# A change to a kernel

A Trainium2 kernel in Tile. Each change is traced through the code before it is run; then its result is given, and at the end why.

## The inputs

From the reference program:

~~~python
D_MODEL = 1024
BATCH = 1
SEQ = 512
DEPTH = 1
GRID_W = 64
CTX_LEN = 256
GLA_HEADS = 4
GLA_DK = 64
GLA_DV = 128
GLA_WIDTH = GLA_HEADS * GLA_DV
GATE_RANK = 16
GATE_NORMALIZER = 16.0
CHUNK = 64
POOL_WINDOWS = (2, 4, 8, 16)
POOL_GROUP = 128
POOL_WIDTH = POOL_GROUP * len(POOL_WINDOWS)
MIX_WIDTH = GLA_WIDTH + POOL_WIDTH
Q_COLS = GLA_HEADS * GLA_DK
K_COLS = GLA_HEADS * GLA_DK
V_COLS = GLA_WIDTH
G_COLS = GLA_WIDTH
A_COLS = 2 * GATE_RANK
P_COLS = POOL_WIDTH
OFF_K = Q_COLS
OFF_V = OFF_K + K_COLS
OFF_G = OFF_V + V_COLS
OFF_A = OFF_G + G_COLS
OFF_P = OFF_A + A_COLS
IN_COLS = OFF_P + P_COLS
N_GROUPS = 4
EXPERTS_PER_GROUP = 8
N_EXPERTS = N_GROUPS * EXPERTS_PER_GROUP
TOP_K_INNER = 2
D_EXPERT = 256
EPS = 1e-6
DEPTH_2 = 2
N_A_LAYERS = DEPTH_2 // 2
N_B_LAYERS = DEPTH_2 - N_A_LAYERS
GDN_HEADS = 8
GDN_DK = 128
GDN_DV = 128
GDN_KDIM = GDN_HEADS * GDN_DK
GDN_VDIM = GDN_HEADS * GDN_DV
QKV_DIM = 2 * GDN_KDIM + GDN_VDIM
CONV_WIDTH = 4
SB_HEADS = 8
def setup_inputs(seed=0):
    out = dict(first_inputs(seed))
    for name, value in second_inputs(seed + 1).items():
        if name != "x":
            out[name + "_2"] = value
    return out
def setup_inputs(seed=0):
    import zlib
    import numpy as np
    out = dict(_drawn_inputs(seed))
    spreads = {}
    factors = {'attn_norm_2': 5.377,
     'ffn_norm_2': 5.193,
     'gdn_o_gain_2': 8.0,
     'kv_norm_2': 23.134,
     'k_gain_2': 22.888,
     'sb_q_gain_2': 26.708}
    for name, (base, spread) in spreads.items():
        noise = np.random.default_rng([zlib.crc32(name.encode()), seed]).standard_normal(out[name].shape)
        drawn = base * np.exp(spread * noise) if base else spread * noise
        out[name] = __import__('jax').numpy.asarray(drawn.astype(out[name].dtype))
    for name, factor in factors.items():
        out[name] = (out[name] * factor).astype(out[name].dtype)
    return out
~~~

## The kernel

This version passes the check below. Parts that the changes do not touch are left out, as marked.

~~~python
from contextlib import ExitStack, contextmanager
from itertools import chain
import numpy as np
import concourse.bacc as bacc
import concourse.bass as bass
import concourse.tile as tile
from concourse import mybir
from concourse._compat import with_exitstack
from concourse.bass_utils import run_bass_kernel_spmd
F = mybir.dt.float32
FR = mybir.dt.float32r
I32 = mybir.dt.int32
# ... lines 13 to 16 left out
P = 128
# ... lines 18 to 39 left out
    same = (i // 64) == (j // 64)
# ... lines 41 to 85 left out
        s.tiles, s.rings = {}, {}
# ... lines 87 to 135 left out
class Engine:
    def __init__(s, K, name, eng):
        s.K, s.name, s.eng = K, name, eng
        s.t = 0.0
        s.window, s.busy, s.slow = 1, 0.0, 2
# ... lines 141 to 161 left out
    def paced(s, start, dt, share):
        W = 4096 / 1200.0
        while start >= s.window * W:
            s.slow = (1 if s.busy > 0.97 * W else 2) if s.slow == 2 else (2 if s.busy < 0.4 * W else 1)
            s.busy = 0.0
# ... lines 167 to 169 left out
        while b > s.window * W:
            s.busy += (s.window * W - a) * share
            a = s.window * W
            s.slow = (1 if s.busy > 0.97 * W else 2) if s.slow == 2 else (2 if s.busy < 0.4 * W else 1)
            s.busy = 0.0
            s.window += 1
        s.busy += (b - a) * share
# ... lines 177 to 216 left out
        s.tensor, s.vector = Engine(K, "PE", nc.tensor), Engine(K, "DVE", nc.vector)
# ... lines 218 to 228 left out
        s.held = {}
# ... lines 230 to 318 left out
                t, own = s.pool.tile([P, 2, 2048], F, name="slot", tag="slot", bufs=SLOTS), True
# ... lines 320 to 336 left out
class Kern:
# ... lines 338 to 343 left out
    def __init__(s, ctx, tc, A, out, dbg=None):
# ... lines 345 to 347 left out
        s.lanes = {"A": [], "I": [], "B": [], "J": [], "C": [], "V": [], "W": [], "X": []}
# ... lines 349 to 357 left out
    def add(s, gen, lane="A", at=None):
# ... lines 359 to 395 left out
        for lane in s.lanes:
# ... lines 397 to 406 left out
    def drain(s, lane=None, left=0):
# ... lines 408 to 428 left out
        mm(ps, ah, bh, start=first, stop=False, skip_group_check=True)
        mm(ps, ah, bl, start=False, stop=False, skip_group_check=True)
        mm(ps, al, bh, start=False, stop=last, skip_group_check=True)
    def fm_pair(s, key, parts, evict, ks=None, beside=None):
# ... lines 433 to 435 left out
        pss = [[s.la_tile(lane="B") if i else s.mm_tile() for m in range(2)] for i, q in enumerate(parts)]
        for c in range(0, len(ks), kt):
            wh, wl = s.ws.next(key)
            for (xh, xl, n), pp in zip(parts, pss):
                for m in range(2):
# ... lines 441 to 448 left out
                    for _ in range(2 if len(ks) == kt else 1):
                        if next(beside, s) is not s:
                            s.tick()
        for _ in beside:
# ... lines 453 to 455 left out
    def la_tile(s, shape=None, lane="A", i=None):
        if lane == "B":
            if i is None:
                i = s.turn = 1 - s.turn
            lane = f"B{i}"
        return s.pp.tile(shape or [P, 512], F, name="l" + lane, tag="l" + lane, bufs=2 if lane == "A" else 1)
    def setup(s):
        nc, tc, ctx = s.nc, s.tc, s.ctx
        s.cp = ctx.enter_context(tc.tile_pool(name="consts", bufs=1))
        s.wp = ctx.enter_context(tc.tile_pool(name="weights", bufs=1))
        s.ap_ = ctx.enter_context(tc.tile_pool(name="acts", bufs=1))
        s.tp = ctx.enter_context(tc.tile_pool(name="temps", bufs=2))
# ... lines 468 to 565 left out
    def prologue(s):
# ... lines 567 to 572 left out
        s.ones = s.cp.tile([P, P], F, name="ones")
        s.eps = s.cp.tile([P, 1], F, name="eps")
        nc.gpsimd.memset(s.ones, 1.0)
# ... lines 576 to 600 left out
        ps = s.la_tile()
# ... lines 602 to 611 left out
    def ada_gen(s, j, ps):
        nc = s.nc
        for c in range(4):
            w, _ = s.ws.next(f"ada{j}")
# ... lines 616 to 621 left out
    def ada_steps(s, j):
        ps = s.la_tile() if j == 3 else s.mm_tile()
# ... lines 624 to 629 left out
    def columns_gen(s, j, ms):
        nc = s.nc
        p2 = s.la_tile([P, 8, 2], "C")
# ... lines 633 to 684 left out
    def raw_gen(s):
        nc = s.nc
        for k in range(KT):
            ps = s.la_tile()
# ... lines 689 to 710 left out
    def context_gen(s, ch, cl):
        nc = s.nc
        for k in range(KT):
            ps = s.la_tile()
# ... lines 715 to 729 left out
    def pool_gen(s, pool):
# ... lines 731 to 733 left out
        for g in range(4):
# ... lines 735 to 748 left out
            ps = s.la_tile()
# ... lines 750 to 763 left out
            ps = s.la_tile()
# ... lines 765 to 777 left out
    def gla(s, pool):
        nc = s.nc
        V, S, G, PE = nc.vector, nc.scalar, nc.gpsimd, nc.tensor
        N = T + NCTX
# ... lines 782 to 787 left out
        def gates(m, d, lane):
            z, zc = s.la_tile(lane=lane), s.la_tile(lane=lane)
# ... lines 790 to 794 left out
            e, L, B = (pool.tile([P, N], F, name=n, tag=n + lane, bufs=1) for n in ("ge", "gl", "gb"))
# ... lines 796 to 798 left out
            dk[m, d] = e, L, B, pool.tile([P, 8], F, name="gdec", tag="gdec" + lane, bufs=1)
            done.add((m, f"z{d}"))
            yield
        def decays(m, d):
            e, L, B, dec = dk[m, d]
# ... lines 804 to 808 left out
            V.tensor_tensor_scan(out=r_(B[:, :T]), data0=s.gmask, data1=r_(L[:, :T]),
                                 initial=0.0, op0=OP.mult, op1=OP.add)
            V.tensor_tensor_scan(out=r_(B[:, T:]), data0=s.ones[:, 0:1].to_broadcast([P, NCTX]),
                                 data1=r_(L[:, T:]), initial=0.0, op0=OP.mult, op1=OP.add)
            B3 = B[:, :T].rearrange("p (n c) -> p n c", c=64)
# ... lines 814 to 816 left out
            tot = B[:, N - 1:N] if d == 0 else B[:, T:T + 1]
            V.tensor_scalar(out=e[:, T:], in0=B[:, T:], scalar1=tot, scalar2=-1.0,
# ... lines 819 to 822 left out
            S.activation(L[:, :T], B[:, :T], AF.Exp, scale=1.0 / 16)
            S.activation(B[:, :T], B[:, :T], AF.Exp, scale=-1.0 / 16)
# ... lines 825 to 830 left out
        def direction(m, d, lane):
            yield from wait((m, f"e{d}"))
            ps = lambda: s.la_tile(lane=lane)
            e, L, B, dec = dk[m, d]
# ... lines 835 to 845 left out
            with s.aside():
                V.scalar_tensor_tensor(out=q_, in0=L[:, :T], scalar=0.125, in1=s.qT[:, m],
                                       op0=OP.mult, op1=OP.mult)
                G.tensor_tensor(out=k_, in0=B[:, :T], in1=s.kT[:, m], op=OP.mult)
# ... lines 850 to 877 left out
        def head(m, i, lane):
# ... lines 879 to 882 left out
            ps = lambda: s.la_tile(lane=lane)
# ... lines 884 to 918 left out
        def normed(h, sq):
            pr = s.la_tile(lane="C")
            PE.matmul(pr, s.ones, sq, start=True, stop=True)
            yield
            R = s.tp.tile([P, 512], F, name="gR", tag="nsq", bufs=2)
# ... lines 924 to 937 left out
        for x, lane in enumerate("AB"):
            s.add(gates(0, x, lane), lane)
        s.until(lambda: (0, "z0") in done and (0, "z1") in done)
        for x, lane in enumerate("AB"):
# ... lines 942 to 945 left out
    def block1(s):
# ... lines 947 to 981 left out
        def columns(v, vT, r):
            ps = s.la_tile()
# ... lines 984 to 986 left out
        def ksplit_tok(key, parts, evict):
            tiles = [(xh, xl, t) for xh, xl, n in parts for t in range(n)]
            pss = [(s.mm_tile() if i < 3 else s.la_tile(lane="CBB"[i - 3])) for i in range(len(tiles))]
# ... lines 990 to 1004 left out
        for i, _ in enumerate(s.ada_steps(0)):
# ... lines 1006 to 1008 left out
        for i, _ in enumerate(s.ada_steps(1)):
            s.tick()
            if i == 1:
                s.drain("C")
                for k in range(2):
                    s.feature(k, hh, hl, s.la_tile())
        pss = [s.mm_tile(), s.mm_tile(), s.la_tile(lane="B"), s.la_tile(lane="B")]
        for c in range(4):
            wh, wl = s.ws.next("pp")
            steps = s.ada_steps(c + 2) if c < 2 else iter(())
            for i in range(8):
# ... lines 1020 to 1028 left out
                if c < 3 and i in (2, 5):
                    if i == 2:
                        s.drain("C")
                    s.feature(2 * c + 2 + i // 4, hh, hl, s.la_tile())
            for _ in steps:
# ... lines 1034 to 1120 left out
        s.pairs = Pairs(nc, pm, A["w_e_in"], A["w_e_out"])
        s.pairs.room = SLOTS - 1
        s.pairs.load()
        nc.scalar.tables(AF.Ln)
        s.router_begin()
        for j in range(4):
            out(j, 1)
        s.n2 = st
        s.dump("x1T", s.xT)
    def router_begin(s):
        V, PE = s.nc.vector, s.nc.tensor
        g2 = s.g2 = s.route.tile([P, KT], F, name="g2")
        V.scalar_tensor_tensor(out=g2, in0=s.modT[:, 32:40, 0], scalar=1.0, in1=s.vcol("norm2_g", 0, 8),
                               op0=OP.add, op1=OP.mult)
        V.scalar_tensor_tensor(out=s.g2P, in0=s.modP[:, 1], scalar=1.0, in1=s.g2P, op0=OP.add, op1=OP.mult)
        s.wrg = s.route.tile([P, KT, 36], F, name="wrg")
        V.tensor_tensor(out=s.wrg, in0=s.wr, in1=g2[:, :, None].to_broadcast([P, KT, 36]), op=OP.mult)
        s.x1d = s.dram.tile([T, D], F, name="x1d")
        s.lgp = s.la_tile([P, 5, 36], "C")
        for k in range(KT):
            PE.matmul(s.lgp[:, 4], s.mod(3, k).to_broadcast([P, P]), s.wr[:, k], start=k == 0, stop=k == KT - 1,
                      skip_group_check=True)
    def router_gen(s, k):
        for t in range(4):
            s.nc.tensor.matmul(s.lgp[:, t], s.xT[:, k, t * P:(t + 1) * P], s.wrg[:, k], start=False,
                               stop=k == KT - 1, skip_group_check=True)
        yield
    def rows_gen(s, k, rows):
        ps = s.la_tile([P, 4, P])
        for t in range(4):
            s.nc.tensor.transpose(ps[:, t], s.xT[:, k, t * P:(t + 1) * P], s.ident)
        yield
        s.nc.scalar.activation(rows[:, :, k * P:(k + 1) * P], ps, AF.Copy)
        if k % 4 == 3:
            c = slice((k - 3) * P, (k + 1) * P)
            s.nc.scalar.dma_start(out=s.x1d[:, c].rearrange("(t p) f -> p t f", p=P), in_=rows[:, :, c])
        yield
    def moe(s):
        nc, A = s.nc, s.A
        V, S, G, PE = nc.vector, nc.scalar, nc.gpsimd, nc.tensor
        tt, stt, ts_ = V.tensor_tensor, V.scalar_tensor_tensor, V.tensor_scalar
        outer = s.moe_stack
        pm = s.pm
        s.pairs.extra.append(s.ap_.tile([P, 2, 2048], F, name="slot0", tag="ah"))
        s.pairs.load()
        acc = s.n2["acc"]
        s.drain()
        p2 = s.la_tile([P, 4, 2])
        for t in range(4):
            PE.matmul(p2[:, t], acc[:, t * P:(t + 1) * P], s.ones[:, 0:2], start=True, stop=True,
                      skip_group_check=True)
        def sm(name, shape, dt=F):
            return pm.tile([P] + shape, dt, name=name)
        al = s.ap_.tile([P, 4, D], F, name="moex", tag="al")
        xw = [al[:, i].rearrange("p (k c) -> p k c", k=KT) for i in range(2)]
        xg2 = sm("xg2", [2, D])
        xg = [al[:, 2], al[:, 3], xg2[:, 0], xg2[:, 1]]
        lsr = s.tp.tile([P, 2, P], FR, name="lsr", tag="R", bufs=2)
        G.tensor_copy(lsr[:, 0], s.c[:, C_US:C_US + P])
        G.tensor_copy(lsr[:, 1], s.ones)
        iota = sm("iota", [T])
        for t in range(4):
            G.tensor_scalar(out=iota[:, t * P:(t + 1) * P], in0=s.c[:, C_IOTA:C_IOTA + P], scalar1=128.0 * t,
                            scalar2=None, op0=OP.add)
        G.memset(xg2, 0.0)
        G.memset(al[:, 2:4], 0.0)
        def gate_gen():
            last = None
            for j in (10, 11):
                ps = s.mm_tile()
                for _ in s.ada_gen(j, ps):
                    yield
                    if last:
                        next(last)
                        last = None
                        yield
                ms = s.tp.tile([P, 256], F, name="ms", tag="hF", bufs=2)
                S.activation(ms, ps[:, 0:256], AF.Copy)
                yield
                last = s.columns_gen(j, ms)
# ... lines 1201 to 1209 stand in the diff
        tt(out=lg, in0=s.lgp[:, 0:4], in1=Rt[:, :, None].to_broadcast([P, 4, 36]), op=OP.mult)
        tt(out=lg, in0=lg, in1=s.lgp[:, 4:5].to_broadcast([P, 4, 36]), op=OP.add)
        def first_max(x, n, off, name):
            mx = sm(name + "m", [4])
            V.tensor_reduce(out=mx, in_=x, axis=AX.X, op=OP.max)
            key = sm(name + "k", [4, n])
            tt(out=key, in0=x, in1=mx[:, :, None].to_broadcast([P, 4, n]), op=OP.is_ge)
            tt(out=key, in0=key, in1=s.c[:, None, off:off + n].to_broadcast([P, 4, n]), op=OP.mult)
            km = sm(name + "q", [4])
            V.tensor_reduce(out=km, in_=key, axis=AX.X, op=OP.max)
            tt(out=key, in0=key, in1=km[:, :, None].to_broadcast([P, 4, n]), op=OP.is_equal)
            return key, mx
        oh, gm = first_max(lg[:, :, 0:4], 4, C_MISC + 8, "gr")
        ge = sm("gexp", [4, 4])
        pr = sm("lepr", [4, 4, 8])
        tt(out=pr, in0=lg[:, :, 4:36].rearrange("p t (g e) -> p t g e", g=4),
           in1=oh[:, :, :, None].to_broadcast([P, 4, 4, 8]), op=OP.mult)
        le = sm("le", [4, 8])
        V.tensor_reduce(out=le, in_=pr.rearrange("p t g e -> p t e g"), axis=AX.X, op=OP.add)
        o1, m1 = first_max(le, 8, C_MISC, "e1")
        stt(out=le, in0=o1, scalar=-1e30, in1=le, op0=OP.mult, op1=OP.add)
        o2, m2 = first_max(le, 8, C_MISC, "e2")
        M = sm("M", [2, 4, 2, 8, 2])
        onehot = lambda e, i, o: [
            e.tensor_tensor(out=M[:, i, :, h, :, m], in0=oh[:, :, g:g + 1].to_broadcast([P, 4, 8]), in1=o, op=OP.mult)
            for g, (h, m) in enumerate(((0, 0), (1, 1), (1, 0), (0, 1)))]
        onehot(G, 0, o1)
        onehot(V, 1, o2)
        Mf = M.rearrange("p i t h e m -> p i t (h e m)")
        sel = sm("sel", [4, NE], FR)
        tt(out=sel, in0=Mf[:, 0], in1=Mf[:, 1], op=OP.add)
        e2 = sm("e2x", [4])
        tt(out=e2, in0=m2, in1=m1, op=OP.subtract)
        tt(out=ge, in0=lg[:, :, 0:4], in1=gm[:, :, None].to_broadcast([P, 4, 4]), op=OP.subtract)
        S.activation(e2, e2, AF.Exp)
        S.activation(ge, ge, AF.Exp)
        rp, pc = s.la_tile([P, 4, NE]), s.la_tile([P, NE])
        for n in range(4):
            PE.matmul(rp[:, n:], lsr[:, min(n, 1)], sel[:, 0:4 - n], start=n == 0, stop=n == 3, skip_group_check=True)
        for t in range(4):
            PE.matmul(pc, lsr[:, 1], sel[:, t], start=t == 0, stop=t == 3)
        go(2)
        den, gp, gates = sm("den", [4]), sm("gp", [4]), sm("gates", [2, 4])
        ts_(out=den, in0=e2, scalar1=1.0, scalar2=None, op0=OP.add)
        V.tensor_reduce(out=gp, in_=ge, axis=AX.X, op=OP.add)
        tt(out=den, in0=den, in1=gp, op=OP.mult)
        V.reciprocal(gates[:, 0], den)
        tt(out=gates[:, 1], in0=gates[:, 0], in1=e2, op=OP.mult)
        place0, step = sm("place0", [4]), sm("step", [4])
        tt(out=step, in0=oh[:, :, 1], in1=oh[:, :, 3], op=OP.add)
        ts_(out=place0, in0=step, scalar1=-32.0, scalar2=64.0, op0=OP.mult, op1=OP.add)
        ts_(out=step, in0=place0, scalar1=-2.0, scalar2=None, op0=OP.mult)
        cnt, more, cap = sm("cnt", [NE]), sm("more", [NP]), sm("cap", [NP, 2])
        moi = sm("moi", [NP], I32)
        ts_(out=more, in0=pc.rearrange("p (q m) -> p q m", m=2)[:, :, 1], scalar1=32.0, scalar2=None, op0=OP.is_gt)
        ts_(out=cap[:, :, 0], in0=more, scalar1=-32.0, scalar2=96.0, op0=OP.mult, op1=OP.add)
        ts_(out=cap[:, :, 1], in0=more, scalar1=32.0, scalar2=32.0, op0=OP.mult, op1=OP.add)
        capf = cap.rearrange("p q m -> p (q m)")
        tok1, Rh, Rl = sm("tok1", [4]), sm("Rh", [4], FR), sm("Rl", [4], FR)
        gh, gl = sm("gh", [2, 4], FR), sm("gl", [2, 4], FR)
        G.tensor_scalar(out=tok1, in0=s.c[:, C_TOK:C_TOK + 4], scalar1=1.0, scalar2=None, op0=OP.add)
        vals, Mq = sm("vals", [2, 4, 5, NP], FR), sm("Mq", [2, 4, NP])
        halves = lambda x, xh, xl: (G.tensor_copy(xh, x),
                                    G.tensor_tensor(out=xl, in0=x, in1=xh.bitcast(F), op=OP.subtract))
        entry = lambda i, n, x: G.tensor_tensor(out=vals[:, i, :, n], in0=Mq[:, i],
                                                in1=x[:, :, None].to_broadcast([P, 4, NP]), op=OP.mult)
        halves(Rt, Rh, Rl)
        for i in range(2):
            x = M[:, i].rearrange("p t h e m -> p t (h e) m")
            G.tensor_tensor(out=Mq[:, i], in0=x[:, :, :, 0], in1=x[:, :, :, 1], op=OP.add)
            for n, x in enumerate((tok1, Rh.bitcast(F), Rl.bitcast(F))):
                entry(i, n, x)
        halves(gates, gh, gl)
        G.tensor_copy(moi, more)
        for i in range(2):
            entry(i, 3, gh[:, i].bitcast(F))
            entry(i, 4, gl[:, i].bitcast(F))
        rank, rm = sm("rank", [8]), s.tp.tile([P, 3, 4, NE], F, name="rm", tag="hF", bufs=2)
        pl, rm = rm[:, 2], rm[:, 0:2]
        tt(out=pl, in0=rp, in1=capf[:, None].to_broadcast([P, 4, NE]), op=OP.is_ge)
        stt(out=pl, in0=pl, scalar=FAR, in1=rp, op0=OP.mult, op1=OP.add)
        tt(out=rm, in0=Mf, in1=pl[:, None].to_broadcast([P, 2, 4, NE]), op=OP.mult)
        V.tensor_reduce(out=rank, in_=rm.rearrange("p i t e -> p (i t) e"), axis=AX.X, op=OP.add)
        place = sm("place", [8])
        b8 = lambda x: x[:, None].to_broadcast([P, 2, 4])
        p8, r8 = (x.rearrange("p (i t) -> p i t", i=2) for x in (place, rank))
        tt(out=p8, in0=r8, in1=b8(place0), op=OP.is_ge)
        tt(out=p8, in0=p8, in1=b8(step), op=OP.mult)
        tt(out=p8, in0=p8, in1=b8(place0), op=OP.add)
        tt(out=place, in0=place, in1=rank, op=OP.add)
        with s.aside():
            S.activation(cnt, pc, AF.Copy)
        _, dyn = nc.values_load_multi_w_load_instructions(
# ... lines 1303 to 1308 stand in the diff
            o = s.tp.tile([P, 4, P], FR, name="oh4", tag="nsq", bufs=2)
            tt(out=o, in0=s.c[:, None, C_IOTA:C_IOTA + P].to_broadcast([P, 4, P]),
               in1=place[:, h, None].to_broadcast([P, 4, P]), op=OP.is_equal)
            for t in range(4):
                PE.matmul(tp_, o[:, t], vals[:, i, t], start=i == 0 and t == 0, stop=i == 1 and t == 3)
        over_, mx, mi = sm("over", [NE]), sm("cmx", [1]), sm("cmi", [1], I32)
        tt(out=over_, in0=cnt, in1=capf, op=OP.subtract)
        ts_(out=over_, in0=over_, scalar1=0.0, scalar2=None, op0=OP.max)
        V.tensor_reduce(out=mx, in_=over_, axis=AX.X, op=OP.max)
        V.tensor_copy(mi, mx)
        src, tk, lo, sums = sm("src", [NP], I32), sm("tk", [NP]), sm("low", [2, NP]), sm("sums", [2, NP])
        Rs, gt = sums[:, 0], sums[:, 1]
        def rows_of(src, tk, t1):
            ts_(out=tk, in0=t1, scalar1=0.5, scalar2=FAR, op0=OP.is_lt, op1=OP.mult)
            stt(out=src, in0=t1, scalar=-1.0, in1=tk, op0=OP.add, op1=OP.add)
            ts_(out=tk, in0=t1, scalar1=-1.0, scalar2=None, op0=OP.add)
        rows_of(src, tk, tp_[:, 0])
        both = tp_[:, 1:5].rearrange("p (a b) q -> p a b q", b=2)
        S.activation(lo, both[:, :, 1], AF.Copy)
        tt(out=sums, in0=both[:, :, 0], in1=lo, op=OP.add)
        go(1)
        def gather(x, rows):
            G.indirect_dma_start(out=x, out_offset=None, in_=s.x1d[:, :],
                                 in_offset=bass.IndirectOffsetOnAxis(ap=rows, axis=0),
                                 bounds_check=T - 1, oob_is_err=False)
        for j in range(4):
            gather(xg[j], src[:, j:j + 1])
        go(100)
        def x_in(x, g, half):
            ps = s.la_tile([P, 4, P])
            for i in range(4):
                PE.transpose(ps[:, i], g[:, 512 * half + i:512 * half + 512:4], s.ident)
            for i in range(4):
                k = 4 * half + i
                a, b = s.g2P[:, k:k + 1], s.modP[:, 0, k:k + 1]
                if k % 2:
                    ts_(out=x[:, k], in0=ps[:, i], scalar1=a, scalar2=b, op0=OP.mult, op1=OP.add)
                else:
                    S.activation(x[:, k], ps[:, i], AF.Identity, scale=a, bias=b)
        def quad(ps, x, w, j, k, c, first, last):
            for g in range(4):
                wg = w[:, bass.ds(dyn[j], 1), k, c] if g == 0 else w[:, g == 1, k, c]
                PE.matmul(ps[32 * g:32 * g + 32], x[:, 32 * g:32 * g + 32], wg, start=first, stop=last,
                          skip_group_check=True)
        def hid_t(hid):
            ps = s.la_tile()
            for k in range(2):
                PE.transpose(ps[:, k * P:(k + 1) * P], hid[:, k::2], s.ident)
            hT = pm.tile([P, 2, P], F, name="hT", tag="hT", bufs=2)
            V.tensor_copy(hT.rearrange("p k c -> p (k c)"), ps[:, :256])
            return hT
        def hidden(ps, gate):
            sa = pm.tile([P, 256], F, name="sa", tag="sa", bufs=1)
            S.activation(sa, ps[:, 0:256], AF.Silu)
            hid = pm.tile([P, 256], F, name="hid", tag="hid", bufs=1)
            stt(out=hid, in0=ps[:, 256:512], scalar=gate, in1=sa, op0=OP.mult, op1=OP.mult)
            return hid
        def finish(pss, j):
            if j < NP - 2:
                yh, yl = (s.wp.tile([P, D], FR, name=n, tag=n, bufs=3) for n in ("whi", "wlo"))
            else:
                y = pm.tile([P, 2, D], FR, name="ylast", tag="slot", bufs=SLOTS)
                yh, yl = y[:, 0], y[:, 1]
            for q in range(2):
                s.split(yh[:, q * 512:(q + 1) * 512], yl[:, q * 512:(q + 1) * 512], pss[q])
            to = pm.tile([P, T], FR, name="to", tag="to", bufs=3)
            G.tensor_scalar(out=to, in0=iota, scalar1=tk[:, j:j + 1], scalar2=None, op0=OP.is_equal)
            return yh, yl, to
        def combine(group, k):
            ps = s.la_tile()
            c = slice(k * P, (k + 1) * P)
            for i, (yh, yl, to) in enumerate(group):
                PE.matmul(ps, yh[:, c], to, start=i == 0, stop=False)
                PE.matmul(ps, yl[:, c], to, start=False, stop=i == len(group) - 1)
            return ps
        def into_x(ps, k):
            stt(out=s.xT[:, k], in0=ps, scalar=s.mod(5, k), in1=s.xT[:, k], op0=OP.mult, op1=OP.add)
        def scaled(j):
            x, r = xg[j % 4], Rs[:, j:j + 1]
            if j:
# ... lines 1389 to 1392 left out
            for half in range(2):
                x_in(xw[j % 2], xg[j % 4], half)
            if j + 4 < NP:
                gather(xg[j % 4], src[:, j + 4:j + 5])
        def over(e, tk96, R96, gt96):
            g, x, y = (s.wp.tile([P, 1024], F, name="o" + n, tag="whi", bufs=3) for n in "gxy")
            x = x.rearrange("p (k c) -> p k c", k=KT)
            weights = lambda: s.wp.tile([P, 1024], F, name="ow", tag="wlo", bufs=3)
            tn, rn, gn, sn = sm("otn", [1]), sm("orn", [1]), sm("ogn", [1]), sm("osn", [1], I32)
            one = lambda a: a[:, bass.ds(e, 1)]
            V.tensor_copy(rn, one(R96))
            V.tensor_copy(gn, one(gt96))
            t1 = sm("ot1", [1])
            V.tensor_copy(t1, one(tk96))
            rows_of(sn, tn, t1)
            gather(g, sn)
            ts_(out=g, in0=g, scalar1=rn, scalar2=None, op0=OP.mult)
            for half in range(2):
                x_in(x, g, half)
            ps = s.mm_tile()
            for c in range(4):
                w = weights().rearrange("p (k c) -> p k c", k=2)
                rows = A["w_e_in"][:, 512 * (c // 2):512 * (c // 2) + 512][bass.ds(e, 1)]
                nc.sync.dma_start(out=w, in_=rows.rearrange("o (p q k) c -> p (o q) k c", q=2, k=2)[:, c % 2])
                for k in range(2):
                    PE.matmul(ps, x[:, 2 * c + k], w[:, k], start=c == k == 0, stop=c == 3 and k == 1)
            hT = hid_t(hidden(ps, gn))
            pss = [s.la_tile(lane="B") for q in range(2)]
            for k in range(2):
                w = weights()
                rows = A["w_e_out"][bass.ds(e, 1)]
                nc.sync.dma_start(out=w, in_=rows.rearrange("o (p k) c -> p (o k) c", k=2)[:, k])
                for q in range(2):
                    PE.matmul(pss[q], hT[:, k], w[:, q * 512:(q + 1) * 512], start=k == 0, stop=k == 1)
            for q in range(2):
                V.tensor_copy(y[:, q * 512:(q + 1) * 512], pss[q])
            to = s.tp.tile([P, T], F, name="oto", tag="R", bufs=2)
            ts_(out=to, in0=iota, scalar1=tn, scalar2=None, op0=OP.is_equal)
            for k in range(KT):
                ps = s.la_tile()
                PE.matmul(ps, y[:, k * P:(k + 1) * P], to, start=True, stop=True)
                into_x(ps, k)
        def by_expert(out, x):
            x = x.rearrange("p (q m) -> p m q", m=2)
            for b, (h, m) in enumerate(((0, 0), (1, 1), (1, 0), (0, 1))):
                V.tensor_copy(out[:, 8 * b:8 * b + 8], x[:, m, 8 * h:8 * h + 8])
        most = nc.values_load(mi[0:1, 0:1], min_val=0, max_val=T)
        s.aloof = True
        with s.tc.If(most > 0):
            base, now, beyond = sm("base", [1]), sm("now", [1], I32), sm("beyond", [8])
            ovi, tab = sm("ovi", [NE], I32), [sm(f"tab{n}", [NE]) for n in range(3)]
            G.memset(base, 0.0)
            rm = s.tp.tile([P, 2, 4, NE], F, name="orm", tag="hF", bufs=2)
            tt(out=rm, in0=Mf, in1=capf[:, None, None].to_broadcast([P, 2, 4, NE]), op=OP.mult)
            V.tensor_reduce(out=beyond, in_=rm.rearrange("p i t e -> p (i t) e"), axis=AX.X, op=OP.add)
            tt(out=beyond, in0=rank, in1=beyond, op=OP.subtract)
            ts_(out=beyond, in0=beyond, scalar1=-FAR, scalar2=None, op0=OP.add)
            with s.tc.For_i(0, T // P, 1) as r:
                by_expert(ovi, over_)
                V.tensor_reduce(out=mx, in_=over_, axis=AX.X, op=OP.max)
                V.tensor_copy(mi, mx)
                left = nc.values_load(mi[0:1, 0:1], min_val=0, max_val=T)
                with s.tc.If(left > 0):
                    tb = s.la_tile([P, 3, NE])
                    for i in range(2):
                        vv = s.tp.tile([P, 4, 3, NE], F, name="ovv", tag="R", bufs=2)
                        for n, x in enumerate((tok1, Rt, gates[:, i])):
                            tt(out=vv[:, :, n], in0=Mf[:, i], in1=x[:, :, None].to_broadcast([P, 4, NE]), op=OP.mult)
                        for t in range(4):
                            o = s.tp.tile([P, P], F, name="oh", tag="nsq", bufs=2)
                            ts_(out=o, in0=s.c[:, C_IOTA:C_IOTA + P], scalar1=base,
                                scalar2=beyond[:, 4 * i + t:4 * i + t + 1], op0=OP.add, op1=OP.is_equal)
                            PE.matmul(tb, o, vv[:, t], start=i == 0 and t == 0, stop=i == 1 and t == 3)
                    for n in range(3):
                        by_expert(tab[n], tb[:, n])
                    with s.tc.For_i(0, NE, 1) as e:
                        V.tensor_copy(now, ovi[:, bass.ds(e, 1)])
                        n = nc.values_load(now[0:1, 0:1], min_val=0, max_val=T)
                        with s.tc.If(n > 0):
                            over(e, *tab)
# ... lines 1473 to 1478 stand in the diff
        s.pairs.load()
        scaled(0)
        operand(0)
        hid, group, todo = None, [], []
        piece = lambda: todo and into_x(combine(*todo[0]), todo.pop(0)[1])
        for i in range(NP + 1):
            if i < NP:
                ps = s.mm_tile()
                for c in range(2):
                    w = s.pairs.next()
                    if c == 0 and i + 1 < NP:
                        scaled(i + 1)
                    for k in range(4):
                        quad(ps, xw[i % 2][:, 4 * c + k], w, i, k, slice(0, 512), c == k == 0, c == 1 and k == 3)
                    if c == 0 and hid is not None:
                        hT = hid_t(hid)
                        while todo:
                            piece()
                if i + 1 < NP:
                    operand(i + 1)
                new = hidden(ps, gt[:, i:i + 1])
            else:
                while todo:
                    piece()
                hT = hid_t(hid)
                s.ws.limit = 1 << 30
                with s.aside():
                    s.ws.split_to(s.ws.nn + 1)
            if hid is not None:
                w = s.pairs.next()
                pss = [s.la_tile(lane="B") for q in range(2)]
                for q in range(2):
                    for k in range(2):
                        quad(pss[q], hT[:, k], w, i - 1, k, slice(512 * q, 512 * q + 512), k == 0, k == 1)
                group.append(finish(pss, i - 1))
                if len(group) == 2 and i < NP:
                    todo += [(group, k) for k in range(KT)]
                    group = []
            hid = new
        s.head(lambda k: combine(group, k), into_x)
        outer.close()
    def head(s, part, into_x):
        V, G = s.nc.vector, s.nc.gpsimd
        fg, ag = s.vcol("final_norm_g", 0, 8), s.vcol("attn_norm", 0, 8)
        fag = s.route.tile([P, KT], F, name="fag")
        V.tensor_tensor(out=fag, in0=fg, in1=ag, op=OP.mult)
        s.level()
        hh, hl = s.act_tiles()
        st1, st2 = s.norm_begin(), s.norm_begin()
        first = [s.mm_tile() for _ in range(2)]
        add = lambda: None
        for k in range(KT + 2):
            if k < KT:
                ps = part(k)
                x = s.xT[:, k]
                with s.aside():
                    into_x(ps, k)
                    s.nc.scalar.activation(hh[:, k], x, AF.Copy, scale=fag[:, k:k + 1])
                    add()
                    V.scalar_tensor_tensor(out=hl[:, k], in0=x, scalar=fag[:, k:k + 1], in1=hh[:, k].bitcast(F),
                                           op0=OP.mult, op1=OP.subtract)
                    add = s.square(st1, x)
                    if k == KT - 1:
                        add()
                    s.square(st2, x, fg[:, k:k + 1], G)()
            if k > 1:
                kk = k - 2
                if kk % 4 == 0:
                    wh, wl = s.ws.next("gk")
                for m in range(2):
                    s.mm3(first[m], wh[:, kk % 4, m * P:(m + 1) * P], wl[:, kk % 4, m * P:(m + 1) * P],
                          hh[:, kk], hl[:, kk], kk == 0, kk == KT - 1)
        s.dump("x2T", s.xT)
        s.begun = hh, hl, st1, st2, first
    def gdn(s):
        nc, A = s.nc, s.A
        V, S, G, PE = nc.vector, nc.scalar, nc.gpsimd, nc.tensor
        tt, stt = V.tensor_tensor, V.scalar_tensor_tensor
        outer = ExitStack()
        pd = outer.enter_context(s.phase_pool("gdn"))
# ... lines 1559 to 1564 left out
        p1, p2 = s.la_tile(), s.la_tile()
        PE.matmul(p1, s.ones, st1["acc"], start=True, stop=True)
        PE.matmul(p2, s.ones, st2["acc"], start=True, stop=True)
# ... lines 1568 to 1608 left out
        bankC = lambda sh=[4, P]: s.la_tile([P] + sh, "C")
# ... lines 1610 to 1661 left out
        def norm_gen(x, h, ss):
# ... lines 1663 to 1666 left out
            for t in range(4):
                for c in range(2):
                    o = 64 * c if ss is kss else 64 - 64 * c
                    PE.matmul(p[o:o + 64, t], q[:, t * P + 64 * c:t * P + 64 * c + 64], s.ones[:, 0:2],
# ... lines 1671 to 1704 left out
        bankB, bankI = (lambda i=i: s.la_tile([P, 4, P], "B", i) for i in range(2))
# ... lines 1706 to 1761 left out
        def levels(g):
            yield from wait("solve")
            for n in range(4):
# ... lines 1765 to 1771 left out
                B = XTs[g][:, n]
                pz = bankI()
                for h in range(4):
                    PE.matmul(pz[:, h], B[:, h], XT[:, h], start=True, stop=True, skip_group_check=True)
                yield
                S.activation(B, pz, AF.Copy)
                yield
                pt = bankI()
                for h in range(4):
                    PE.matmul(pt[:, h], X[:, h], B[:, h], start=True, stop=True, skip_group_check=True)
                yield
                tt(out=B, in0=XT, in1=pt, op=OP.add)
# ... lines 1784 to 1832 left out
        def scan(g, t):
# ... lines 1834 to 1836 left out
            bank = lambda: s.la_tile([P, 4, P], "A")
# ... lines 1838 to 1842 left out
            o = s.tp.tile([P, 512], F, name="on", tag="R", bufs=2).rearrange("p (h c) -> p h c", h=4)
# ... lines 1844 to 1908 left out
        for g in range(2):
            s.add(lower(g, (0, 1), bankI), "I")
            s.add(lower(g, (2, 3), bankB), "B")
# ... lines 1912 to 1914 left out
        for g in range(2):
            for t in range(4):
                s.add(prep(g, t), "B")
# ... lines 1918 to 1927 left out
        parts, held = [(hh, hl, T)], []
        for key, _, j in s.GDN_ORDER:
# ... lines 1930 to 1993 left out
    def rstd_gen(s, R, st):
        ps = s.la_tile()
        s.nc.tensor.matmul(ps, s.ones, st["acc"], start=True, stop=True)
# ... lines 1997 to 1999 left out
    def ffn(s, layer, **out):
# ... lines 2001 to 2004 left out
        R = pf.tile([P, T], F, name="fR")
        s.add(s.rstd_gen(R, s.st), at=s.st["at"])
# ... lines 2007 to 2039 left out
    def sb(s):
        nc, A = s.nc, s.A
        V, S, G, PE = nc.vector, nc.scalar, nc.gpsimd, nc.tensor
# ... lines 2043 to 2045 left out
        R = pb.tile([P, T], F, name="sR")
        Rt = pb.tile([P, 4], F, name="sRt")
        lsr = pb.tile([P, 2, P], FR, name="lsr")
        V.tensor_copy(lsr[:, 0], s.c[:, C_LS:C_LS + P])
        V.tensor_copy(lsr[:, 1], s.ones)
# ... lines 2051 to 2056 left out
        def norm_gen():
            ps = s.la_tile()
            PE.matmul(ps, s.ones, st["acc"], start=True, stop=True)
            p2 = s.la_tile([P, 4, 2])
            for t in range(4):
                PE.matmul(p2[:, t], st["acc"][:, t * P:(t + 1) * P], s.ones[:, 0:2], start=True, stop=True,
# ... lines 2063 to 2069 left out
        def attend(h, kT, qT, v, lane):
            bank = lambda: s.la_tile(lane=lane)
# ... lines 2072 to 2077 left out
            for (x, gain, r), p in zip(both, ps):
                PE.matmul(p, s.ones, r, start=True, stop=True)
# ... lines 2080 to 2113 left out
            def rest(base, blocks):
                z = bank()
                first = True
                for b in blocks:
                    o = OFF[b] - base
                    todo = [(0, b)] + [(1, j) for j in range(b + 1, 4)]
                    for i, (w, j) in enumerate(todo):
                        for x in (fh, fl):
                            PE.matmul(z[:, o + (j - b) * P:o + 512 - b * P], lsr[:, w], x[:, seg(j, j)],
# ... lines 2123 to 2154 left out
        s.add(norm_gen(), at=st["at"])
        done = set()
        for j in range(4):
# ... lines 2158 to 2170 left out
            pss = [s.mm_tile() for _ in range(2)]
# ... lines 2172 to 2187 left out
        for lane in "AB":
# ... lines 2189 to 2193 left out
    def store_out(s, pool):
        nc = s.nc
        held = {}
        def store(k, x):
# ... lines 2198 to 2201 left out
            ps = s.la_tile()
# ... lines 2203 to 2251 left out
def kernel(**inputs):
    arrays = prepare(inputs)
    nc = bacc.Bacc("TRN2", target_bir_lowering=False, num_devices=1)
    A = {n: nc.dram_tensor(f"in_{n}_dram", a.shape, mybir.dt.from_np(a.dtype), kind="ExternalInput").ap()
# ... lines 2256 to 2262 left out
~~~

## The check

Each version is built for the chip and then run in the instruction-level simulator with its race detector on. The run must end, and the outputs must be finite and agree with the reference within bounds. A version can fail by a data race, a semaphore race, a deadlock, NaN or inf, wrong values, a read of memory that it has not written, or a refusal by the build. The simulator fills memory that was never written with NaN and refuses most reads of bytes that still belong to an earlier tile. Tile gives a tile its slot at its first write; tiles of one tag take their slots in the order in which the code first writes them, while other ready work may be reordered; a deadlock over slots is found when the kernel is built. The race detector takes semaphore waits and drains, with what follows from them, as order. Queue order serves between TensorE's matmuls and transposes, except in the row-tile case below; on another engine it does not order a compute instruction's write after an earlier compute instruction's read, whatever the distance. It also counts as data races, when nothing orders them, two engines on one PSUM bank and 32-partition quadrant, reads included; two matmuls from different row tiles of one tiling mode into one bank and quadrant; and two Pool instructions in which different Q7 cores both read or both write the same 16 partitions, the cores being counted from each operand's start partition. A wait on an engine's compute instruction covers its earlier compute instructions. Most reads of SBUF or PSUM bytes last written under another tensor's name are refused, padding included.

## Change 1, to the kernel above

~~~diff
--- before.py
+++ after.py
@@ -1201,9 +1201,14 @@
                 next(last)
                 yield
             next(last)
+        def busy(n):
+            ps = s.la_tile(lane="B")
+            for _ in range(n):
+                PE.matmul(ps[:, 0:256], lsr[:, 1], lsr.rearrange("p a c -> p (a c)"), start=True, stop=True)
         gg = gate_gen()
         go = lambda n=1: [next(gg, None) for _ in range(n)]
         go(4)
+        busy(28)
         Rt = sm("Rt2", [4])
         s.rsqrt_(Rt, p2[:, :, 0], 1.0 / D)
         lg = sm("lg", [4, 36])
@@ -1303,6 +1308,7 @@
             moi[0:1, 0:NP], engines=[ET.PE], min_val=0, max_val=1,
             skip_runtime_bounds_check_because="the result of a comparison: 0 or 1")
         go(1)
+        busy(6)
         tp_ = s.la_tile([P, 5, NP])
         for i in range(2):
             h = slice(4 * i, 4 * i + 4)
@@ -1473,6 +1479,7 @@
                 ts_(out=base, in0=base, scalar1=128.0, scalar2=None, op0=OP.add)
                 ts_(out=over_, in0=over_, scalar1=-128.0, scalar2=0.0, op0=OP.add, op1=OP.max)
         s.aloof = False
+        busy(10)
         warm = sm("warm", [1])
         S.activation(warm, s.eps, AF.Silu)
         s.pairs.room += 1
~~~

### Trace

1. Hunks in order. Hunk 1 defines `busy(n)`: one `s.la_tile(lane="B")` per call (tag `lB0` or `lB1`, one buffer each), then n matmuls into `ps[:, 0:256]`, reading `lsr[:, 1]` and flattened `lsr`. It also calls `busy(28)` before `Rt2`. Hunk 2 calls `busy(6)` after the PE register load of `moi`. Hunk 3 calls `busy(10)` after the `most > 0` block. Touched: two PSUM banks, the toggle `s.turn`, and the life of `lsr` (pool `temps`, tag `R`, `bufs=2`).

2. Operands. `lsr` is `[P, 2, P]` FR, so `lsr[:, 1]` is 128x128 and the flattened view is 128x256 with unit step. Both sides are FR, like the existing `PE.matmul(pc, lsr[:, 1], sel[:, t], ...)`. The output is fp32 and 256 x 4 = 1024 bytes, inside a 2 KiB bank. K and M are 128, so no 32-row tile is involved. The operands are legal.

3. Is `lsr` written before `busy(28)`? `G.tensor_copy(lsr[:, 0], ...)` and `G.tensor_copy(lsr[:, 1], s.ones)` cover all 256 columns under that name and stand before `go(4)`. Tile makes PE wait on Pool. Values are 0/1 constants or ones, so sums stay finite.

4. PSUM accumulation. Each busy matmul has `start=True, stop=True`, overwriting its 256 columns and clearing the bank's written bits. Under the Trainium skill's PSUM page that clear would ruin another group open in that bank. The tile has the bank to itself (`bufs=1`, two live tiles never share a bank). `s.lgp`, holding the logits, is in lane C; `p2`, `rp`, `pc` and `tp_` are in lane A; `gate_gen` uses `mm_tile` and, through `columns_gen`, lane C. No group is hit.

5. Are the B banks free? `s.drain()` empties the lanes at the start of `moe`. The projection tiles of `block1` are earlier work; their evictions are partly left out, but nothing printed keeps one for a reader after `busy`. With turn t, `busy(28)` takes 1-t and `busy(6)` takes t. Neither is read, so each is released after its last matmul, in PE order. The n writes to one tile are TensorE against TensorE in queue order.

6. The toggle. The printed calls flip `s.turn` three times, an odd number. `over` and the main loop take pairs with `for q in range(2)`, which then come as the opposite order of B0 and B1. Both members are live either way: q=0 and q=1 get different banks. `bankB`, `bankI` pass `i` explicitly and neither read nor change `s.turn`. Callers of `s.la_tile(lane="B")` without `i` alternate over both banks, so for them a swap of names changes only which of the two banks each takes.

7. Does the longer life of `lsr` break tag `R`? Before, its last read was the `pc` group. Now `busy(10)` reads it after the conditional block. Inside stand `vv = s.tp.tile(..., tag="R", bufs=2)` for i = 0 and 1, and `to = s.tp.tile(..., tag="R", bufs=2)` in `over`. Two slots: `lsr` holds one throughout.

8. Walk for that. `vv` i=0 takes the remaining slot; its last readers are the four `PE.matmul(tb, o, vv[:, t], ...)`, none of which needs `vv` i=1. After t=3 it is released, and `vv` i=1 takes the same slot. Its four matmuls end before `For_i(0, NE, 1)`, so `oto` takes it next and releases it after the k=7 matmul of `over`. The next trip of e, and of r, repeats this. No two of these need to be live at once. Slots come from a free pool, so a held `lsr` does not block its neighbour; under strict rotation `vv` i=1 would want the slot of `lsr`, which would be a cycle. Free-pool allocation closes the question, with that as the residual risk.

9. Correction to the scope of step 8: other `R` users may lie in omitted lines. No user of `R` is printed before `moe`, and the later `on` in `scan` comes after `busy(10)`. The verdict rests on these.

10. Are the bytes of `lsr` intact at `busy(10)`? Since the read is traced under the same tile, its release waits for it, so `vv` and `oto` cannot take that slot. No stale-name read arises, even if the branch is taken.

11. Neighbours on PE. After `busy(6)`, `tp_` is in lane A with its own start. After `busy(10)`, the `quad` groups start in `mm_tile`; the later B pair starts with `k == 0`, clearing per quadrant. No reader of PSUM data on another engine shares the busy banks.

12. Weighing: the only structural risk is the tag `R` slot held across the `If`; it is closed by each `vv` being released by its own matmuls into a free pool. The riskiest access is the `lsr` read in `busy(10)`. No result depends on busy output. The forecast is a pass, with a slot deadlock at build as the alternative.

Verdict before the run: it passes the check (chance of passing: 77 in 100).

### Result

The version deadlocked.

~~~text
DeadlockException: Deadlock detected!
Tile ovv_2838 (needed by I-2790, BassTileConditionalBlock from kernel.py::1447) is waiting for a slot of tag 'R' of pool 'temps' (bufs=2); only 1 of that tag's slots is held (by lsr_2473), but this control-flow block can't start until as many are free as its body uses.
If the tiles on a line above must be live at the same time, raise bufs= for their tag or give some of them another tag.
  line 2265, in kernel: with tile.TileContext(nc) as tc:
~~~

## Trying a fix

The message says that the conditional block, which needs `ovv_2838`, cannot start until as many slots of tag 'R' of pool 'temps' (bufs=2) are free as its body uses; `lsr_2473` holds one. The body of `s.tc.If(most > 0)` writes `ovv` for i = 0 and 1 and, in `over`, `oto`, all under that tag. Before the change, `lsr` was last read by the `pc` matmuls, ahead of the block. The added `busy(10)` reads it behind the block, so its release waits for the block and the block for its release. Steps 7 and 8 counted slots inside the body, not at its entry. `busy(10)` must read operands outside tag 'R' that are written before the block; `sel` and `vals` qualify, with no new storage. The two earlier calls may keep `lsr`.

~~~diff
--- before.py
+++ after.py
@@ -1202,8 +1202,8 @@
                 yield
             next(last)
-        def busy(n):
+        def busy(n, a=lsr[:, 1], b=lsr.rearrange("p a c -> p (a c)")):
             ps = s.la_tile(lane="B")
             for _ in range(n):
-                PE.matmul(ps[:, 0:256], lsr[:, 1], lsr.rearrange("p a c -> p (a c)"), start=True, stop=True)
+                PE.matmul(ps[:, 0:256], a, b, start=True, stop=True)
         gg = gate_gen()
         go = lambda n=1: [next(gg, None) for _ in range(n)]
@@ -1480,5 +1480,5 @@
                 ts_(out=over_, in0=over_, scalar1=-128.0, scalar2=0.0, op0=OP.add, op1=OP.max)
         s.aloof = False
-        busy(10)
+        busy(10, sel.rearrange("p t e -> p (t e)"), vals[:, 0].rearrange("p t n q -> p (t n q)")[:, 0:256])
         warm = sm("warm", [1])
         S.activation(warm, s.eps, AF.Silu)
~~~

The last read of `lsr` is now in `busy(6)`, ahead of the block, so both slots of 'R' can be free at its entry. `sel` gives 4 x 32 = 128 FR columns; `vals[:, 0]` gives 4 x 5 x 16 = 320, of which 256 are read, all written by the `entry` calls and finite. No tile or byte is added. The remaining risk is a wait or slot in left-out lines around the B banks, which the first deadlock could have hidden; it looks small. Chance of passing: 88 in 100.

The patched version passed the check.

The run confirms that reading `sel` and `vals` behind the block removes the deadlock; it tested the three edits together, and not on a chip. The patch cures the fault and keeps all three calls, their counts and their widths. "`busy(10)` must read operands outside tag 'R'" is too strong: a `bufs=` for the tag large enough for the body beside `lsr` would also let the block start. A plain `busy(n)` added behind the block would bring the fault back, since `lsr` stays the default.

## Why change 1 failed

The message gives the deciding rule: this control-flow block starts only when as many slots of the tag are free as its body uses. The original kernel built with `bufs=2`, and one free slot was too few, so the body counts for two. What protected these lines before was that the last printed read of `lsr`, `PE.matmul(pc, lsr[:, 1], sel[:, t], ...)`, stood ahead of the block.

On a chip. The build stops while the instructions are being ordered, so no program exists and nothing reaches a chip.

The trace in hindsight. Step 8 went wrong. It reached the right tile and block, then closed the question with "No two of these need to be live at once" and "a held `lsr` does not block its neighbour". It walked the body's tiles one at a time, as straight-line code, and never asked what the block needs before it starts.

The printed code showed the pieces: `tag="R", bufs=2` on `lsr`, two makings of `vv` under `s.tc.If(most > 0)`, the further `to` in `over`, and `busy(10)` after the block. An `If` is scheduled as one unit, so a slot held by a tile whose last read has to stay behind it cannot come back in time.

Step 8's "strict rotation" cycle is not the one reported; the block never starts. Step 10 is right that `vv` and `oto` cannot take the slot of `lsr`, but its "even if the branch is taken" supposes a block that can start. Step 12 repeated step 8's closure and named the slot deadlock only as an alternative. Step 7's facts on the longer life and the held slot were correct, and the patched version shortens that life again by ending it at `busy(6)`.

Step 6 erred in a point without effect here: only `busy(28)` and `busy(6)` stand before `over`, so two flips leave its order of B0 and B1 as it was, and only what follows `busy(10)` is swapped. Step 11's last sentence is too broad, also without effect here: `V.tensor_copy(y[:, q * 512:(q + 1) * 512], pss[q])` in `over` reads lane B tiles on another engine, in the same two banks at another time, and Tile orders these uses.

To carry over. When an added read after a Tile `If` or loop extends a tile's life across that block, count the slots of its tag that the block's body uses as needed together at entry, and compare with `bufs` less the slots held across it by tiles that the body does not use. Count the body's tiles under the tag, but at most `bufs`: here the body makes three printed tiles under the tag, yet the original built with two slots.
